# A change to a kernel

A Trainium2 kernel in raw Bass. Each change is traced through the code before it is run; then its result is given, and at the end why.

## The inputs

From the reference program:

~~~python
D_MODEL = 2048
BATCH = 1
SEQ = 256
DEPTH = 1
GRID_W = 64
CTX_LEN = 256
N_MIXERS = 3
N_MOD = 6
MLP_HIDDEN = 4 * D_MODEL
NORM_EPS = 1e-6
FNET_GROUPS = 8
FNET_GROUP_DIM = D_MODEL // FNET_GROUPS
HGRN_EXPAND = 128
HGRN_HEADS = D_MODEL // HGRN_EXPAND
HGRN_DK = HGRN_EXPAND
HGRN_DV = D_MODEL // HGRN_HEADS
HGRN_F = HGRN_HEADS * HGRN_DK
HGRN_CHUNK = 16
DIFF_HEAD_DIM = 128
DIFF_HEADS = D_MODEL // (2 * DIFF_HEAD_DIM)
DIFF_V_DIM = 2 * DIFF_HEAD_DIM
Q_BLOCK = 128
ROPE_BASE = 10000.0
F32 = jnp.float32
CHUNK = 64
HEAD_DIM = 128
N_HEADS_SB = 8
N_HEADS_FOX = 8
W_SB = N_HEADS_SB * HEAD_DIM
W_FOX = N_HEADS_FOX * HEAD_DIM
MIX_WIDTH = W_SB + W_FOX
IN_COLS = 3 * W_SB + 3 * W_FOX + N_HEADS_FOX
D_FF = 4 * D_MODEL
EPS = 1e-6
_drawn_inputs = setup_inputs
def setup_inputs(seed=0):
    out = dict(first_inputs(seed))
    for name, value in second_inputs(seed + 1).items():
        if name != "x":
            out[name + "_2"] = value
    return out
def setup_inputs(seed=0):
    import zlib
    import numpy as np
    out = dict(_drawn_inputs(seed))
    spreads = {}
    factors = {'b_mod': 3.573}
    for name, (base, spread) in spreads.items():
        noise = np.random.default_rng([zlib.crc32(name.encode()), seed]).standard_normal(out[name].shape)
        drawn = base * np.exp(spread * noise) if base else spread * noise
        out[name] = __import__('jax').numpy.asarray(drawn.astype(out[name].dtype))
    for name, factor in factors.items():
        out[name] = (out[name] * factor).astype(out[name].dtype)
    return out
~~~

## The kernel

This version passes the check below. Parts that the changes do not touch are left out, as marked.

~~~python
from collections import defaultdict
from contextlib import ExitStack, contextmanager
import numpy as np
import concourse.bass as bass
from concourse import mybir
P = 128
SEQ = 256
D = 2048
TT = SEQ // P
KT = D // P
CW = 512
NC = D // CW
HALVES = KT // 2
LEAD = 4
RAW = 4
QUARTERS = 4
HD = 128
HEADS = 8
GH = 4
GROUPS = 4
EPS = 1e-6
GROUP_DIM = 256
FG = D // GROUP_DIM
MASKED = -1e30
C_ID, C_GE, C_LE, C_ONE, C_SB, C_FOX = 0, 128, 256, 384, 512, 896
C_ALL = 1280
V_C, V_G0, V_G2, V_GA, V_GM, V_GO = (KT * i for i in range(6))
V_ALL = 6 * KT
GATE_AHEAD = 10
FNET_AFTER = range(2, 14)
SEQ_AHEAD = 5
SHIFT_AT = GATE_AHEAD + len(FNET_AFTER) - KT
MOD_AFTER = (2, 5, 8, 11, 14, 18, 22, 26)
MOD_LOOPS = KT // len(MOD_AFTER)
TURN_BANKS = (0, 1, 4, 5, 6, 7, 2, 3)
SLOTS = {5: (("z", 0),), 7: (("z", 1), ("mid", 0)), 10: (("z", 2), ("mid", 1), ("out", 0)),
         13: (("z", 3), ("mid", 2), ("out", 1)), 15: (("mid", 3), ("out", 2)), 18: (("out", 3),),
         21: (("turn", 0),), 23: (("turn", 1),)}
LAST_SLOTS = {0: (("z", 0),), 2: (("z", 1), ("mid", 0)), 4: (("z", 2), ("mid", 1), ("out", 0)),
              6: (("z", 3), ("mid", 2), ("out", 1)), 8: (("mid", 3), ("out", 2)), 9: (("out", 3),),
              11: (("turn", 0), ("turn", 1))}
OUT_ORDER = [(0, 0), (0, 1), (0, 2), (1, 0), (1, 1), (1, 2), (0, 3), (1, 3)] + \
            [(c, j) for c in (2, 3) for j in range(4)]
class Tally:
    def __init__(self):
        self.c = defaultdict(int)
        self.q, self.start, self.per = None, 0, {}
    def at(self, name, d=0):
        v = self.c[name] + d
        per = self.per.get(name, 0)
        return v if self.q is None or per == 0 else self.q * per + (v - self.start * per)
    def add(self, name, k=1):
        self.c[name] += k
    def arrived(self):
        v = 16 * (self.c["raw"] // RAW + 1)
        per = 16 * (self.per.get("raw", 0) // RAW)
        return v if self.q is None or per == 0 else self.q * per + (v - self.start * per)
    @contextmanager
    def loop(self, eng, start, stop, **per):
        before = dict(self.c)
        with eng.Fori(start, stop) as q:
            self.q, self.start, self.per = q, start, per
            yield q
        self.q, self.start, self.per = None, 0, {}
        for name in set(self.c) | set(per):
            one = self.c[name] - before.get(name, 0)
            assert one == per.get(name, 0), (name, one)
            self.c[name] = before.get(name, 0) + one * (stop - start)
def in_column(g, r):
    kind, part = divmod(g, 2)
    return kind * 3 * HEADS * HD + r * HEADS * HD + part * CW
def program(nc, x, c_in, w_mod, b_mod, norm_g, w_mlp_in, w_mlp_out, fnet_w, g_attn, w_in, b_f,
            g_out_sb, g_out_fox, w_out, g_mlp, w_up, w_down, g_final, consts, dft, select, out):
    dt = mybir.dt
    f32, f32r = dt.float32, dt.float32r
    ACT = mybir.ActivationFunctionType
    ALU = mybir.AluOpType
    AX = mybir.AxisListType
    ctx = ExitStack()
    with ctx:
        def sb(name, shape, dtype=f32):
            return ctx.enter_context(nc.sbuf_tensor(name, shape, dtype))
        def sem(name):
            return ctx.enter_context(nc.semaphore(name))
        raw = sb("raw", [P, RAW, 4 * CW])
# ... lines 86 to 99 left out
        cols = sb("cols", [P, V_ALL])
        silu_t = sb("silu_t", [P, 2 * KT])
        silu_c = sb("silu_c", [P, KT])
        mcol = sb("mcol", [P, 4 * KT])
        scale1 = sb("scale1", [P, KT])
        scale2 = sb("scale2", [P, KT])
# ... lines 106 to 123 left out
        ps = ctx.enter_context(nc.psum_tensor("ps", [P, 8, CW], f32))
        def lin(n):
            return ps[:, 2 * (n % 2):2 * (n % 2) + 2, :]
        def side(b):
            return ps[:, 4 + b, :]
        ident = cst[:, C_ID:C_ID + P]
        ones = cst[:, C_ONE:C_ONE + P]
        h_high, h_low = h_both[:, :, 0, :], h_both[:, :, 1, :]
        def mod_acc(v):
            return scr[:, 0:D] if v in (1, 3) else scr[:, D:2 * D]
        def seq_dft(g):
            g %= SEQ_AHEAD
            if g < 2:
                return grow[:, g * D // 2:(g + 1) * D // 2].rearrange("p (d n) -> p d n", d=2)
            return acc[:, :, (g - 2) * CW:(g - 1) * CW]
# ... lines 139 to 144 left out
        vv = grow[:, :].rearrange("p (b t n) -> p b t n", b=2, t=TT)
        stage = scr[:, 0:TT * CW].rearrange("p (t n) -> p t n", t=TT)
        heads = scr[:, TT * CW:2 * TT * CW].rearrange("p (t n) -> p t n", t=TT)
        normed = scr[:, 2 * TT * CW:3 * TT * CW].rearrange("p (t n) -> p t n", t=TT)
        sel = scr[0:HEADS, 3 * TT * CW:4 * TT * CW].rearrange("p (h n) -> p h n", h=HEADS)
        zs = extra[:, 0:768].rearrange("p (b n) -> p b n", b=2)
        ew = extra[:, 768:1536].rearrange("p (b n) -> p b n", b=2)
        negc = sb("negc", [HEADS, SEQ])
        raw_loaded = [sem(f"raw_loaded{i}") for i in range(RAW)]
        raw_used = sem("raw_used")
        high_ready = sem("high_ready")
        low_first = sem("low_first")
        half_used = sem("half_used")
        x_in, cst_in, dft_in, vec_in = sem("x_in"), sem("cst_in"), sem("dft_in"), sem("vec_in")
        grow_in, gate_in, sel_in = sem("grow_in"), sem("gate_in"), sem("sel_in")
        vec_turned, vec_ready = sem("vec_turned"), sem("vec_ready")
        act_link, vec_link, pool_link = sem("act_link"), sem("vec_link"), sem("pool_link")
        silu_exp, silu_ready = sem("silu_exp"), sem("silu_ready")
        acc_init = [sem(f"acc_init{v}") for v in range(6)]
        mod_read = sem("mod_read")
        mod_cols = sem("mod_cols")
        squared = sem("squared")
        ms_ready, sd_ready, rstd_ready = sem("ms_ready"), sem("sd_ready"), sem("rstd_ready")
        yn_ready = sem("yn_ready")
        seq_done, seq_taken = sem("seq_done"), sem("seq_taken")
        scaled, dft_done = sem("scaled"), sem("dft_done")
        dft_high, dft_low = sem("dft_high"), sem("dft_low")
        acc_zero = sem("acc_zero")
        summed = sem("summed")
        up_taken, up_ready = sem("up_taken"), sem("up_ready")
        t_posed, t_high, t_low = sem("t_posed"), sem("t_high"), sem("t_low")
        xn_ready, n_posed = sem("xn_ready"), sem("n_posed")
        n_scaled, n_high, n_low = sem("n_scaled"), sem("n_high"), sem("n_low")
        gated = sem("gated")
        x_updated = sem("x_updated")
        qkv_taken = sem("qkv_taken")
        a_posed, a_turned = sem("a_posed"), sem("a_turned")
        f_raw, f_high, f_low = sem("f_raw"), sem("f_high"), sem("f_low")
        f_rows, f_turned = sem("f_rows"), sem("f_turned")
        f_sum, f_exp, f_logit, f_ready = sem("f_sum"), sem("f_exp"), sem("f_logit"), sem("f_ready")
        c_sum, c_ready = sem("c_sum"), sem("c_ready")
        z_ready, z_taken, z_logs = sem("z_ready"), sem("z_taken"), sem("z_logs")
        mid_in, mid_ready, mid_taken = sem("mid_in"), sem("mid_ready"), sem("mid_taken")
# ... lines 188 to 196 left out
        def _(eng):
            t = Tally()
            def load(src, shape=None):
                slot = t.c["raw"] % RAW
                if t.c["raw"] >= RAW or t.q is not None:
                    eng.wait_ge(raw_used, t.at("raw", 1 - RAW))
                dst = raw[:, slot, :]
                if shape is not None:
                    dst = dst.rearrange("p (k n) -> p k n", k=4)
                eng.dma_start(dst, src).then_inc(raw_loaded[slot], 16)
                t.add("raw")
            def chunk(w, row, col):
                load(w[bass.ds(row, 4 * P), bass.ds(col, CW)].rearrange("(k p) n -> p k n", p=P), 4)
            def mod_tile(unit, kk):
                load(w_mod[bass.ds(kk * P, P), unit * D:(unit + 1) * D])
            eng.wait_ge(vec_in, 16 * 8)
            for i in range(RAW):
                mod_tile(0, i)
            for unit in range(2):
                with t.loop(eng, 1 if unit == 0 else 0, KT // RAW, raw=RAW) as q:
                    for i in range(RAW):
                        mod_tile(unit, q * RAW + i)
            for kk in range(GATE_AHEAD):
                mod_tile(2, kk)
            behind = [(2, kk) for kk in range(GATE_AHEAD, KT)] + [(3, kk) for kk in range(SHIFT_AT)]
# ... lines 222 to 230 left out
            def mlp_chunk(w1, w2, q, ch):
                step, j = divmod(ch, 4)
                if step < NC:
                    chunk(w1, j * 4 * P, q * D + step * CW)
                else:
                    chunk(w2, q * D + j * 4 * P, (step - NC) * CW)
# ... lines 237 to 270 left out
            for part in range(2):
                piece = slice(part * D // 2, (part + 1) * D // 2)
                for tt, ready in ((1, final_second), (0, final_first)):
                    eng.wait_ge(ready, part + 1)
                    eng.dma_start(outv[:, tt, piece], acc[:, tt, piece]).then_inc(out_done, 16)
            eng.wait_ge(out_done, 16 * 4)
        @block.gpsimd
        def _(eng):
            for v in range(6):
                if v >= 2:
                    eng.wait_ge(mod_read, v if v == 5 else v - 1)
                eng.memset(mod_acc(v), 0.0).then_inc(pool_link, 1)
                eng.wait_ge(pool_link, v + 1)
                eng.dma_start(mod_acc(v)[0:1, :], b_mod[0:1, v * D:(v + 1) * D]).then_inc(acc_init[v], 16)
                if v == 3:
                    eng.wait_ge(dft_done, FG)
# ... lines 287 to 295 left out
            eng.memset(acc[:, :, :], 0.0).then_inc(acc_zero, 1)
            eng.wait_ge(mod_read, 6)
            eng.wait_ge(n_posed, 2 * TT * NC)
            eng.dma_start(sel, select).then_inc(sel_in, 16)
# ... lines 300 to 302 left out
        def _(eng):
            t = Tally()
            def half(n, hh, high, low):
                slot = t.c["half"] % LEAD
                if t.c["half"] % 2 == 0:
                    t.add("chunk")
                    eng.wait_ge(low_first, t.at("chunk", 0))
                else:
                    t.add("raw")
                    eng.wait_ge(raw_used, t.at("raw", 0))
                for tt in range(TT):
                    for kk in range(2):
                        k = 2 * hh + kk
                        wh = w_high[:, slot, kk * CW:(kk + 1) * CW]
                        wl = w_low[:, slot, kk * CW:(kk + 1) * CW]
                        ah = high[:, k, tt * P:(tt + 1) * P]
                        al = low[:, k, tt * P:(tt + 1) * P]
                        dst = lin(n)[:, tt, :]
                        eng.matmul(dst, ah, wh, start=(k == 0), stop=False)
                        eng.matmul(dst, ah, wl, start=False, stop=False)
                        last = eng.matmul(dst, al, wh, start=False, stop=(k == KT - 1))
                last.then_inc(half_used, 1)
                t.add("half")
            def sum_partitions_to_columns(v, place):
                if place:
                    eng.wait_ge(mod_cols, t.c["mod_cols"])
                for j in range(KT):
                    last = eng.matmul(ps[:, 3, place * KT + j:place * KT + j + 1],
                                      mod_acc(v)[:, j * P:(j + 1) * P], ones[:, 0:1], start=True, stop=True)
                last.then_inc(mod_read, 1)
                t.add("mod_cols")
            def sum_partitions_to_rows(v):
                for j in range(NC):
                    last = eng.matmul(side(j), ones, mod_acc(v)[:, j * CW:(j + 1) * CW], start=True, stop=True)
                last.then_inc(mod_read, 1)
                t.add("mod_cols")
            def turn(dst, src):
                for b in range(4):
                    last = eng.transpose(dst[:, b * P:(b + 1) * P], src[:, b * P:(b + 1) * P], ident)
                return last
            def norm_turn(first, stop):
                for i in range(first, stop):
                    j, tt = divmod(i, TT)
                    t.add("norm")
                    eng.wait_ge(xn_ready, t.c["norm"])
                    turn(ps[:, TURN_BANKS[i], :], acc[:, tt, j * CW:(j + 1) * CW]).then_inc(n_posed, 1)
            def h_ready(hh):
                if hh % 2 == 0:
                    eng.wait_ge(n_low, t.c["norm"] - 6 + hh)
            def turn_hidden(tt, mods_read):
                if tt == 0:
                    eng.wait_ge(up_ready, t.at("up", 0))
                if t.c["t"] % (2 * NC):
                    eng.wait_ge(t_low, t.at("t", 0))
                elif mods_read:
                    eng.wait_ge(mod_cols, mods_read)
                turn(side(0), hidden[:, tt, :]).then_inc(t_posed, 1)
                t.add("t")
            def mlp(start, stop, mods=(), mods_read=0):
                def step(n, c, high, low, first):
                    for hh in range(HALVES):
                        first(hh)
                        half(n, hh, high, low)
                        if t.c["half"] % 2 == 0 and (4 * n + hh // 2) - 2 in mods:
                            t.add("raw")
                        if 1 <= n <= NC and hh in (1, 3):
                            turn_hidden(hh // 2, mods_read)
                with t.loop(eng, start, stop, half=64, chunk=32, raw=32 + len(mods), summed=NC, up=NC, t=2 * NC):
                    for c in range(NC):
                        if c < 2:
                            eng.wait_ge(summed, t.at("summed", c - 1))
                        else:
                            eng.wait_ge(up_taken, t.at("up", -1))
                        step(c, c, h_high, h_low, h_ready if c == 0 else lambda hh: None)
                        t.add("up")
                    for c in range(NC):
                        if c < 2:
                            eng.wait_ge(up_taken, t.at("up", c - 1))
                        else:
                            eng.wait_ge(summed, t.at("summed", -1))
                        def hidden_ready(hh):
                            if c == 0 and hh % 2 == 0:
                                eng.wait_ge(t_low, t.at("t", hh + 2 - 2 * NC) if hh < 6 else t.at("t", 0))
                        step(NC + c, c, u_high, u_low, hidden_ready)
                        t.add("summed")
# ... lines 388 to 393 left out
            def over_sequence(g):
                for d in range(2):
                    k = 2 * g + d
                    for tt in range(TT):
                        last = eng.matmul(side(2 * (g % 2) + d), acc[:, tt, k * P:(k + 1) * P],
                                          tables[:, tt, 0:2 * SEQ], start=(tt == 0), stop=(tt == 1))
                last.then_inc(seq_done, 1)
# ... lines 401 to 404 left out
            for v in range(2):
                t.add("raw", KT)
                eng.wait_ge(raw_used, t.c["raw"])
                sum_partitions_to_columns(v, v)
            for g in range(FG):
                eng.wait_ge(scaled, g + 1)
# ... lines 411 to 414 left out
                for e in range(2):
                    dst = lin(g)[:, 0, e * SEQ:(e + 1) * SEQ]
                    for d in range(2):
                        eng.matmul(dst, tables[:, d, e * P:(e + 1) * P], seq_dft(g)[:, d, 0:SEQ],
                                   start=(d == 0), stop=False)
                        last = eng.matmul(dst, tables[:, d, 2 * SEQ + e * P:2 * SEQ + (e + 1) * P],
                                          seq_dft(g)[:, d, SEQ:2 * SEQ], start=False, stop=(d == 1))
                last.then_inc(dft_done, 1)
            eng.wait_ge(dft_low, FG)
            t.add("raw", GATE_AHEAD)
            for c in range(NC):
                if c >= 2:
                    eng.wait_ge(summed, c - 1)
                for hh in range(HALVES):
                    half(c, hh, h_high, h_low)
                    ch = 4 * c + hh // 2
                    if hh % 2 and ch in FNET_AFTER:
                        t.add("raw")
                    if hh % 2 and ch == 10:
                        sum_partitions_to_rows(2)
                t.add("summed")
            t.add("raw", KT - SHIFT_AT)
            eng.wait_ge(raw_used, t.c["raw"])
            eng.wait_ge(summed, NC)
            sum_partitions_to_columns(3, 2)
            norm_turn(0, 7)
            t.add("raw", KT)
            eng.wait_ge(raw_used, t.c["raw"])
            sum_partitions_to_columns(4, 3)
            eng.wait_ge(mod_cols, 5)
            norm_turn(7, 8)
            mlp(0, MOD_LOOPS, MOD_AFTER)
            sum_partitions_to_rows(5)
            mlp(MOD_LOOPS, QUARTERS, mods_read=6)
            norm_turn(0, 8)
            def forget_logits():
                eng.wait_ge(f_low, 1)
                for k in range(KT):
                    piece = slice(k * HEADS, (k + 1) * HEADS)
                    both = h_both[:, k, :, :].rearrange("p e s -> p (e s)")
                    eng.matmul(side(2)[0:HEADS, :], wf_high[:, piece], both, start=(k == 0), stop=False)
                    last = eng.matmul(side(2)[0:HEADS, 0:SEQ], wf_low[:, piece], h_high[:, k, :],
                                      start=False, stop=(k == KT - 1))
                last.then_inc(f_sum, 1)
            def forget_turn():
                eng.wait_ge(f_rows, 1)
                for tt in range(TT):
                    last = eng.transpose(side(3)[:, tt * HEADS:(tt + 1) * HEADS], negc[:, tt * P:(tt + 1) * P],
                                         cst[0:HEADS, C_ID:C_ID + HEADS])
                last.then_inc(f_turned, 1)
            def forget_sums():
                eng.wait_ge(f_ready, 1)
                lf = [fl[:, tt * HEADS:(tt + 1) * HEADS] for tt in range(TT)]
                le, one = cst[:, C_LE:C_LE + P], ones
                eng.matmul(side(3)[0:HEADS, 0:SEQ], lf[0], cst[:, C_LE:C_LE + SEQ], start=True, stop=False)
                eng.matmul(side(3)[0:HEADS, P:SEQ], lf[1], le, start=False, stop=True)
                col = side(3)[:, SEQ:SEQ + 2 * HEADS]
                eng.matmul(col[:, 0:HEADS], le, lf[0], start=True, stop=True)
                eng.matmul(col[:, HEADS:2 * HEADS], one, lf[0], start=True, stop=False)
                eng.matmul(col[:, HEADS:2 * HEADS], le, lf[1], start=False, stop=True).then_inc(c_sum, 1)
            def scores(g, i):
                n = t.c["z"]
# ... lines 477 to 481 left out
                if g < 2:
                    eng.matmul(bank[:, 0:SEQ], k_h[:, 0:P], q_h, start=True, stop=True)
                    eng.matmul(bank[:, SEQ:384], k_h[:, P:SEQ], q_h[:, P:SEQ], start=True, stop=True)\
                       .then_inc(z_ready, 1)
                else:
# ... lines 487 to 489 left out
                    s_h = sel[:, GH * (g - 2) + i, :]
                    eng.matmul(bank[:, 0:P], q_h[:, 0:P], k_h[:, 0:P], start=True, stop=False)
                    eng.matmul(bank[:, 0:P], s_h, negc[:, 0:P], start=False, stop=True)
                    eng.matmul(bank[:, P:384], q_h[:, P:SEQ], k_h, start=True, stop=False)
                    eng.matmul(bank[:, P:384], s_h, negc[:, :], start=False, stop=True)\
                       .then_inc(z_ready, 1)
                t.add("z")
# ... lines 497 to 529 left out
            def turn_mixed(g, tt):
                if tt == 0:
                    eng.wait_ge(mixed_ready, g + 1)
                    eng.wait_ge(a_turned, min(4 * (g + 2), 4 * GROUPS))
                else:
                    eng.wait_ge(m_scaled, 2 * g + 1)
                turn(side(0), normed[:, tt, :]).then_inc(m_posed, 1)
            def attention(g, jobs):
                for job, i in jobs:
                    {"z": scores, "mid": middle, "out": weigh_values, "turn": turn_mixed}[job](g, i)
            def turn_qk(n, tt):
                g, r = divmod(n, 3)
                done = 4 * g + 2 * r + tt
                if tt == 0:
                    eng.wait_ge(qkv_taken, n + 1)
                if done:
                    eng.wait_ge(a_turned, done)
                if r == 0 and tt == 0 and g >= 2:
                    eng.wait_ge(m_scaled, 2 * (g - 1))
                turn(side(0), stage[:, tt, :]).then_inc(a_posed, 1)
# ... lines 550 to 585 left out
        def _(eng):
            t = Tally()
            def link(ins):
                ins.then_inc(act_link, 1)
                t.add("link")
                eng.wait_ge(act_link, t.at("link", 0))
            def high_part():
                h = t.c["high"]
                slot = t.c["raw"] % RAW
                if h % 2 == 0:
                    eng.wait_ge(raw_loaded[slot], t.arrived())
                if h >= LEAD or t.q is not None:
                    eng.wait_ge(half_used, t.at("high", 1 - LEAD))
                eng.activation(w_high[:, h % LEAD, :], raw[:, slot, (h % 2) * 2 * CW:(h % 2 + 1) * 2 * CW],
                               ACT.Copy).then_inc(high_ready, 1)
                t.add("high")
                if h % 2:
                    t.add("raw")
            def square_sum(src, column):
                if t.c["squared"] or t.q is not None:
                    eng.wait_ge(squared, t.at("squared", 0))
                t.add("squared")
                eng.activation(junk[:, :], src, ACT.Square, accum_out=ssq[:, column:column + 1])\
                   .then_inc(squared, 1)
            def step_squares(target, c, done):
                eng.wait_ge(summed, done)
                for tt in range(TT):
                    square_sum(target[:, tt, c * CW:(c + 1) * CW], tt * NC + c)
            def root():
                t.add("root")
                eng.wait_ge(ms_ready, t.c["root"])
                eng.activation(sd[:, :], ms[:, :], ACT.Sqrt).then_inc(sd_ready, 1)
            def scale_turned(i, scale, shift):
                j = i // TT
                t.add("norm")
                eng.wait_ge(n_posed, t.c["norm"])
                if t.c["norm"] > 2:
                    eng.wait_ge(n_low, t.c["norm"] - 2)
                for b in range(4):
                    k = 4 * j + b
                    src, dst = ps[:, TURN_BANKS[i], b * P:(b + 1) * P], turned[:, i % 2, b * P:(b + 1) * P]
                    if shift is None:
                        last = eng.activation(dst, src, ACT.Copy, scale=scale[:, k:k + 1])
                    else:
                        last = eng.activation(dst, src, ACT.Identity, scale=scale[:, k:k + 1],
                                              bias=shift[:, k:k + 1])
                last.then_inc(n_scaled, 1)
            def residual_squares():
                for i in range(TT * NC):
                    tt, j = divmod(i, NC)
                    t.add("x_updated")
                    eng.wait_ge(x_updated, t.c["x_updated"])
                    square_sum(xs[:, tt, j * CW:(j + 1) * CW], i)
            def mlp_body(target, mods=(), ahead=True):
                for y in range(64):
                    if y < 60 or ahead:
# ... lines 642 to 672 left out
            eng.wait_ge(vec_ready, 1)
            eng.activation(silu_t[:, 0:KT], cols[:, V_C:V_C + KT], ACT.Exp, scale=-1.0).then_inc(silu_exp, 1)
            eng.wait_ge(x_in, 16)
            for i in range(TT * NC):
# ... lines 677 to 688 left out
            eng.wait_ge(seq_taken, SEQ_AHEAD)
            eng.wait_ge(mod_cols, 2)
            def scale_and_shift(g):
                if g >= SEQ_AHEAD:
                    eng.wait_ge(seq_done, g + 1)
                    eng.wait_ge(dft_done, g - SEQ_AHEAD + 1)
                for d in range(2):
                    k = 2 * g + d
                    dst = seq_dft(g)[:, d, :]
                    ins = eng.activation(dst, dst if g < SEQ_AHEAD else side(2 * (g % 2) + d), ACT.Copy,
                                         scale=scale1[:, k:k + 1])
                link(ins)
                for d in range(2):
# ... lines 702 to 706 left out
            for g in range(FG):
                if g + 1 < FG:
                    scale_and_shift(g + 1)
                eng.wait_ge(dft_done, g + 1)
                eng.activation(h_high[:, 2 * g:2 * g + 2, :],
                               lin(g)[:, 0, :].rearrange("p (e s) -> p e s", e=2), ACT.Copy).then_inc(dft_high, 1)
            t.add("raw", 2 * KT + GATE_AHEAD)
            def fnet_high():
                high_part()
                if t.c["high"] % 2 == 0 and t.c["high"] // 2 - 1 in FNET_AFTER:
                    t.add("raw")
            for _ in range(LEAD):
                fnet_high()
            for y in range(NC * HALVES):
                if y < NC * HALVES - LEAD:
                    fnet_high()
                if y % HALVES == 7:
                    t.add("done", 8)
                    t.add("summed")
                    step_squares(acc, y // HALVES, t.c["summed"])
            t.add("raw", KT - SHIFT_AT + KT)
            root()
            residual_squares()
            root()
            eng.wait_ge(mod_cols, 5)
            for i in range(TT * NC):
                scale_turned(i, scale2, mcol[:, 2 * KT:3 * KT])
                if i % 2:
                    high_part()
            with t.loop(eng, 0, MOD_LOOPS, high=64, raw=32 + len(MOD_AFTER), t=2 * NC, done=64, up=NC, summed=NC,
                        squared=TT * NC):
                mlp_body(acc, MOD_AFTER)
            for q in range(MOD_LOOPS, QUARTERS):
                mlp_body(acc)
            root()
            residual_squares()
            root()
            for i in range(TT * NC):
                scale_turned(i, cols[:, V_GA:V_GA + KT], None)
            def take_qkv(n):
                g, r = divmod(n, 3)
                t.add("done", 8)
                eng.wait_ge(half_used, t.c["done"])
                if r < 2:
                    if n:
                        eng.wait_ge(a_posed, 4 * g + 2 * r)
                    eng.activation(stage, lin(n), ACT.Copy, scale=(float(HD) ** -0.5 if r == 0 else 1.0))\
                       .then_inc(qkv_taken, 1)
# ... lines 755 to 758 left out
            def forget_high():
                eng.wait_ge(f_raw, 48)
                eng.activation(wf_high[:, :], wf[:, :], ACT.Copy).then_inc(f_high, 1)
            def forget_gate():
                eng.wait_ge(f_logit, 1)
                link(eng.activation(fe[:, :], fl[:, :], ACT.Abs))
                link(eng.activation(fe[:, :], fe[:, :], ACT.Exp, scale=-1.0))
                eng.activation(fe[:, :], fe[:, :], ACT.Ln, bias=1.0).then_inc(f_exp, 1)
# ... lines 767 to 782 left out
            def take_middle(g, i):
                n = t.c["mid"]
                t.add("mid")
                if n >= 2:
                    eng.wait_ge(o_ready, n - 1)
                if g < 2:
                    eng.wait_ge(mid_taken, n + 1)
                    eng.activation(probs[:, n % 2, :], ew[:, n % 2, :], ACT.Exp).then_inc(probs_ready, 1)
                else:
                    eng.wait_ge(mid_ready, n + 1)
                    eng.activation(probs[:, n % 2, :], side(2)[:, 0:384], ACT.Copy).then_inc(probs_ready, 1)
            def head_root(g, i):
                if i == 3:
                    eng.wait_ge(hms_ready, g + 1)
                    eng.activation(hsd[:, :], hms[:, :], ACT.Sqrt).then_inc(hsd_ready, 1)
            def take_mixed(g, tt):
                eng.wait_ge(m_posed, 2 * g + tt + 1)
                if 2 * g + tt:
                    eng.wait_ge(m_low, 2 * g + tt)
                for b in range(4):
                    k = V_GO + 4 * g + b
                    last = eng.activation(fin[:, b * P:(b + 1) * P], side(0)[:, b * P:(b + 1) * P],
                                          ACT.Copy, scale=cols[:, k:k + 1])
                last.then_inc(m_scaled, 1)
            def attention(g, jobs):
                for job, i in jobs:
                    {"z": score_logs, "mid": take_middle, "out": head_root, "turn": take_mixed}[job](g, i)
# ... lines 810 to 828 left out
            for i in range(TT * NC):
                scale_turned(i, cols[:, V_GM:V_GM + KT], None)
            with t.loop(eng, 0, QUARTERS - 1, high=64, raw=32, t=2 * NC, done=64, up=NC, summed=NC,
                        squared=TT * NC):
                mlp_body(xs)
# ... lines 834 to 836 left out
            eng.wait_ge(final_gained, NC)
            for part in range(2):
                piece = acc[:, 0, part * D // 2:(part + 1) * D // 2]
                eng.activation(piece, piece, ACT.Copy, scale=rstd[:, 0:1]).then_inc(final_first, 1)
        @block.vector
        def _(eng):
            t = Tally()
            def link(ins):
                ins.then_inc(vec_link, 1)
                t.add("link")
                eng.wait_ge(vec_link, t.at("link", 0))
            def low_part():
                h = t.c["low"]
                slot = t.c["raw"] % RAW
                piece = slice((h % 2) * 2 * CW, (h % 2 + 1) * 2 * CW)
                eng.wait_ge(high_ready, t.at("low", 1))
                eng.tensor_tensor(w_low[:, h % LEAD, :], raw[:, slot, piece], w_high[:, h % LEAD, :].bitcast(f32),
                                  ALU.subtract).then_inc(raw_used if h % 2 else low_first, 1)
                t.add("low")
                if h % 2:
                    t.add("raw")
            def mod_tile(v, kk):
                slot = t.c["raw"] % RAW
                eng.wait_ge(raw_loaded[slot], t.arrived())
                if t.c["raw"]:
                    eng.wait_ge(raw_used, t.at("raw", 0))
                eng.scalar_tensor_tensor(out=mod_acc(v), in0=raw[:, slot, :], scalar=silu_c[:, bass.ds(kk, 1)],
                                         in1=mod_acc(v), op0=ALU.mult, op1=ALU.add).then_inc(raw_used, 1)
                t.add("raw")
            def mod_columns(v, place):
                eng.wait_ge(mod_read, v + 1)
                col = mcol[:, place * KT:(place + 1) * KT]
                src = ps[:, 3, place * KT:(place + 1) * KT]
                if place == 0:
                    link(eng.tensor_copy(col, src))
                    eng.tensor_scalar(shift1[:, :], col, float(SEQ), None, ALU.mult).then_inc(mod_cols, 1)
                elif place == 2:
                    eng.tensor_copy(col, src).then_inc(mod_cols, 1)
                else:
                    dst, gain = (scale1, V_G0) if place == 1 else (scale2, V_G2)
                    eng.scalar_tensor_tensor(out=dst[:, :], in0=src, scalar=1.0, in1=cols[:, gain:gain + KT],
                                             op0=ALU.add, op1=ALU.mult).then_inc(mod_cols, 1)
            def mod_rows(v, loads):
                eng.wait_ge(mod_read, v + 1)
                eng.wait_ge(grow_in, 16 * loads)
                for j in range(NC):
                    piece = grow[:, j * CW:(j + 1) * CW]
                    ins = eng.tensor_tensor(piece, side(j), piece, ALU.mult)
                return ins
            def mean_square():
                t.add("root")
                eng.wait_ge(squared, t.c["squared"])
                link(eng.tensor_reduce(ms[:, :], ssq[:, :].rearrange("p (t c) -> p t c", t=TT), AX.X, ALU.add))
                eng.tensor_scalar(ms[:, :], ms[:, :], 1.0 / D, EPS, ALU.mult, ALU.add).then_inc(ms_ready, 1)
            def invert():
                eng.wait_ge(sd_ready, t.c["root"])
                eng.reciprocal(rstd[:, :], sd[:, :]).then_inc(rstd_ready, 1)
                eng.wait_ge(rstd_ready, t.c["root"])
            def gate(c):
                eng.wait_ge(squared, t.c["squared"])
                if t.c["gated"]:
                    eng.wait_ge(gated, t.c["gated"])
                piece = acc[:, :, c * CW:(c + 1) * CW]
                row = grow[:, c * CW:(c + 1) * CW].unsqueeze(1).to_broadcast([P, TT, CW])
                eng.tensor_tensor(piece, piece, row, ALU.mult).then_inc(gated, 1)
                t.add("gated")
            def update(i):
                tt, j = divmod(i, NC)
                piece = xs[:, tt, j * CW:(j + 1) * CW]
                if i == 0:
                    eng.wait_ge(gated, t.c["gated"])
                eng.scalar_tensor_tensor(out=piece, in0=acc[:, tt, j * CW:(j + 1) * CW], scalar=rstd[:, tt:tt + 1],
                                         in1=piece, op0=ALU.mult, op1=ALU.add).then_inc(x_updated, 1)
                t.add("squared")
                t.add("updated")
            def normalize(i):
                j, tt = divmod(i, TT)
                piece = slice(j * CW, (j + 1) * CW)
                if i == 0 and t.c["updated"]:
                    eng.wait_ge(x_updated, t.c["updated"])
                eng.tensor_scalar(acc[:, tt, piece], xs[:, tt, piece], rstd[:, tt:tt + 1], None, ALU.mult)\
                   .then_inc(xn_ready, 1)
            def split_h(i):
                j, tt = divmod(i, TT)
                t.add("norm")
                src = turned[:, i % 2, :].rearrange("p (b n) -> p b n", b=4)
                high = h_high[:, 4 * j:4 * j + 4, tt * P:(tt + 1) * P]
                eng.wait_ge(n_scaled, t.c["norm"])
                eng.tensor_copy(high, src).then_inc(n_high, 1)
                eng.wait_ge(n_high, t.c["norm"])
                eng.tensor_tensor(h_low[:, 4 * j:4 * j + 4, tt * P:(tt + 1) * P], src, high.bitcast(f32),
                                  ALU.subtract).then_inc(n_low, 1)
            def norm():
                mean_square()
                invert()
                for i in range(TT * NC):
                    normalize(i)
                for i in range(TT * NC):
                    split_h(i)
            def add_step(target, n, c):
                eng.wait_ge(half_used, t.at("done", 0))
                piece = (acc if target is None else target)[:, :, c * CW:(c + 1) * CW]
                if target is None:
                    eng.tensor_copy(piece, lin(n)).then_inc(summed, 1)
                else:
                    eng.tensor_tensor(piece, lin(n), piece, ALU.add).then_inc(summed, 1)
                t.add("summed")
                t.add("squared", TT)
            def gain(c):
                eng.wait_ge(summed, t.at("summed", 0))
                row = grow[:, c * CW:(c + 1) * CW].unsqueeze(1).to_broadcast([P, TT, CW])
                eng.tensor_tensor(acc[:, :, c * CW:(c + 1) * CW], xs[:, :, c * CW:(c + 1) * CW], row, ALU.mult)\
                   .then_inc(final_gained, 1)
            def mlp_body(target, q=0, mods=(), ahead=True, after=None):
                for y in range(64):
                    if y < 60 or ahead:
                        low_part()
                        if t.c["low"] % 2 == 0 and (y // 2) in mods:
                            mod_tile(5, q * len(mods) + mods.index(y // 2))
                    c, hh = divmod(y, HALVES)
                    if 1 <= c <= NC and hh in (1, 3):
# ... lines 958 to 969 left out
                        after(c - 1 - NC)
                if after is not None:
                    after(NC - 1)
            eng.wait_ge(vec_turned, 1)
            eng.tensor_copy(cols[:, :], side(0)[:, 0:V_ALL]).then_inc(vec_ready, 1)
            eng.wait_ge(silu_exp, 1)
            eng.wait_ge(vec_ready, 1)
            link(eng.tensor_scalar(silu_t[:, KT:2 * KT], silu_t[:, 0:KT], 1.0, None, ALU.add))
            link(eng.reciprocal(silu_t[:, 0:KT], silu_t[:, KT:2 * KT]))
            link(eng.tensor_tensor(silu_c[:, :], silu_t[:, 0:KT], cols[:, V_C:V_C + KT], ALU.mult))
            eng.wait_ge(acc_init[0], 16)
            for i in range(2 * RAW):
                mod_tile(0, i)
                if i == 2 * RAW - 2:
                    t.add("squared", TT * NC)
                    mean_square()
            invert()
            with t.loop(eng, 2, KT // RAW, raw=RAW) as q:
                for i in range(RAW):
                    mod_tile(0, q * RAW + i)
            eng.wait_ge(acc_init[1], 16)
            for i in range(RAW):
                mod_tile(1, i)
                if i == 1:
                    mod_columns(0, 0)
            with t.loop(eng, 1, KT // RAW, raw=RAW) as q:
                for i in range(RAW):
                    mod_tile(1, q * RAW + i)
            eng.wait_ge(acc_init[2], 16)
            for i in range(GATE_AHEAD):
                mod_tile(2, i)
                if i == 0:
                    mod_columns(1, 1)
                g = i - (GATE_AHEAD - FG)
                if g >= 0:
                    eng.wait_ge(dft_high, g + 1)
                    eng.tensor_tensor(h_low[:, 2 * g:2 * g + 2, :],
                                      lin(g)[:, 0, :].rearrange("p (e s) -> p e s", e=2),
                                      h_high[:, 2 * g:2 * g + 2, :].bitcast(f32), ALU.subtract).then_inc(dft_low, 1)
            behind = [(2, kk) for kk in range(GATE_AHEAD, KT)] + [(3, kk) for kk in range(KT)]
            def next_tile():
                v, kk = behind.pop(0)
                if kk == 0:
                    eng.wait_ge(acc_init[v], 16)
                mod_tile(v, kk)
            for y in range(-LEAD, NC * HALVES):
                if y < NC * HALVES - LEAD:
                    low_part()
                    ch = t.c["low"] // 2 - 1
                    if t.c["low"] % 2 == 0 and ch in FNET_AFTER:
                        next_tile()
                elif y < NC * HALVES - 1:
                    next_tile()
                if y < 0:
                    continue
                c, hh = divmod(y, HALVES)
                if hh == 7:
                    t.add("done", 8)
                    add_step(None, c, c)
                if y == 2 * 10 + 3:
                    mod_rows(2, 1).then_inc(mod_cols, 1)
                    eng.wait_ge(mod_cols, 3)
                if y in (25, 27):
                    gate((y - 25) // 2)
            behind += [(4, kk) for kk in range(KT)]
            left = len(behind)
            for i in range(left):
                next_tile()
                if i == 0:
                    gate(NC - 2)
                elif i == 1:
                    gate(NC - 1)
                    mean_square()
                elif i == 2:
                    invert()
                elif 3 <= i < 11:
                    update(i - 3)
                elif i == 12:
                    mean_square()
                elif i == 13:
                    invert()
                if 13 <= i < 17:
                    for piece in range(TT):
                        normalize(TT * (i - 13) + piece)
                if i == left - KT + 1:
                    mod_columns(3, 2)
            mod_columns(4, 3)
            for i in range(TT * NC):
                split_h(i)
                if i % 2:
                    low_part()
            eng.wait_ge(acc_init[5], 16)
            eng.wait_ge(acc_zero, 1)
            with t.loop(eng, 0, MOD_LOOPS, low=64, raw=32 + len(MOD_AFTER), t=2 * NC, done=64, squared=TT * NC,
                        summed=NC) as q:
                mlp_body(acc, q, MOD_AFTER)
            mod_rows(5, 2).then_inc(mod_cols, 1)
            for q in range(MOD_LOOPS, QUARTERS - 1):
                mlp_body(acc)
            eng.wait_ge(mod_cols, 6)
            mlp_body(acc, after=gate)
            mean_square()
            invert()
            for i in range(TT * NC):
                update(i)
            norm()
            def forget_low():
                eng.wait_ge(f_high, 1)
                eng.tensor_tensor(wf_low[:, :], wf[:, :], wf_high[:, :].bitcast(f32), ALU.subtract)\
                   .then_inc(f_low, 1)
            def forget_rows():
                eng.wait_ge(f_sum, 1)
                link(eng.tensor_copy(negc[:, :], side(2)[0:HEADS, 0:SEQ]))
                eng.tensor_tensor(negc[:, :], side(2)[0:HEADS, SEQ:2 * SEQ], negc[:, :], ALU.add)\
                   .then_inc(f_rows, 1)
            def forget_logit():
                eng.wait_ge(f_turned, 1)
                eng.tensor_tensor(fl[:, :], side(3)[:, 0:TT * HEADS], bf[:, :], ALU.add).then_inc(f_logit, 1)
            def forget_gate():
                eng.wait_ge(f_exp, 1)
                eng.scalar_tensor_tensor(out=fl[:, :], in0=fl[:, :], scalar=0.0, in1=fe[:, :],
                                         op0=ALU.min, op1=ALU.subtract).then_inc(f_ready, 1)
            def forget_sums():
                eng.wait_ge(c_sum, 1)
                eng.tensor_scalar(negc[:, :], side(3)[0:HEADS, 0:SEQ], -1.0, None, ALU.mult)
                eng.tensor_copy(csum[:, :], side(3)[:, SEQ:SEQ + TT * HEADS]).then_inc(c_ready, 1)
            def turned_qk(n, tt):
                g, r = divmod(n, 3)
                t.add("a")
                eng.wait_ge(a_posed, t.c["a"])
                dst = (qT, kT)[r][:, g % 2, :, tt * P:(tt + 1) * P]
                eng.tensor_copy(dst, side(0).rearrange("p (h n) -> p h n", h=GH)).then_inc(a_turned, 1)
            def mask_scores(g, i):
                n = t.c["z"]
# ... lines 1104 to 1120 left out
            def keep_logs(g, i):
                n = t.c["z"] - 1
                if g < 2:
                    e = ew[:, n % 2, :]
                    eng.wait_ge(z_logs, n + 1)
                    eng.scalar_tensor_tensor(out=e, in0=zs[:, n % 2, :], scalar=0.0, in1=e, op0=ALU.max,
                                             op1=ALU.add).then_inc(mid_in, 1)
            def take_middle(g, i):
                n = t.c["mid"]
                t.add("mid")
                eng.wait_ge(mid_ready, n + 1)
                if g < 2:
                    eng.tensor_tensor(ew[:, n % 2, :], zs[:, n % 2, :], side(2)[:, 0:384], ALU.subtract)\
                       .then_inc(mid_taken, 1)
            def take_out(g, i):
# ... lines 1136 to 1150 left out
                if i == GH - 1:
# ... lines 1152 to 1157 left out
                    link(eng.tensor_reduce(hms[:, :], flat, AX.X, ALU.add))
                    eng.tensor_scalar(hms[:, :], hms[:, :], 1.0 / HD, EPS, ALU.mult, ALU.add).then_inc(hms_ready, 1)
                    eng.wait_ge(hsd_ready, g + 1)
                    link(eng.reciprocal(hrs[:, :], hsd[:, :]))
                    eng.tensor_tensor(flat, src, hrs[:, :].unsqueeze(2).to_broadcast([P, TT * GH, HD]), ALU.mult)\
                       .then_inc(mixed_ready, 1)
            def take_mixed(g, tt):
                src = fin[:, :].rearrange("p (b n) -> p b n", b=4)
                high = u_high[:, 4 * g:4 * g + 4, tt * P:(tt + 1) * P]
                eng.wait_ge(m_scaled, 2 * g + tt + 1)
                eng.tensor_copy(high, src).then_inc(m_high, 1)
                eng.wait_ge(m_high, 2 * g + tt + 1)
                eng.tensor_tensor(u_low[:, 4 * g:4 * g + 4, tt * P:(tt + 1) * P], src, high.bitcast(f32),
                                  ALU.subtract).then_inc(m_low, 1)
            def attention(g, jobs):
                for job, i in jobs:
                    {"z": mask_scores, "mid": take_middle, "out": take_out, "turn": take_mixed}[job](g, i)
                for job, i in jobs:
                    if job == "z":
                        keep_logs(g, i)
# ... lines 1178 to 1210 left out
            for part in range(2):
                piece = acc[:, 1, part * D // 2:(part + 1) * D // 2]
                eng.tensor_scalar(piece, piece, rstd[:, 1:2], None, ALU.mult).then_inc(final_second, 1)
def shape_constants():
    i, j = np.arange(P)[:, None], np.arange(P)[None, :]
# ... lines 1216 to 1227 left out
def kernel(x, c, ctx, c_ctx, w_mod, b_mod, norm_g, w_mlp_in, w_mlp_out, fnet_w_out, hgrn_w_in, hgrn_lb,
# ... lines 1229 to 1243 left out
    for name, a in given:
        arrays[f"in_{name}"] = a
        args.append(nc.dram_tensor(f"in_{name}", a.shape, mybir.dt.from_np(a.dtype), kind="ExternalInput").ap())
    args.append(nc.dram_tensor("out_x", (SEQ, D), mybir.dt.float32, kind="ExternalOutput").ap())
# ... lines 1248 to 1251 left out
~~~

## The check

Each version is built for the chip and then run in the instruction-level simulator with its race detector on. The run must end, and the outputs must be finite and agree with the reference within bounds. A version can fail by a data race, a semaphore race, a deadlock, NaN or inf, wrong values, a read of memory that it has not written, or a refusal by the build. The simulator fills memory that was never written with NaN and refuses most reads of bytes that still belong to an earlier tile. The race detector takes semaphore waits and drains, with what follows from them, as order. Queue order serves between TensorE's matmuls and transposes, except in the row-tile case below; on another engine it does not order a compute instruction's write after an earlier compute instruction's read, whatever the distance. It also counts as data races, when nothing orders them, two engines on one PSUM bank and 32-partition quadrant, reads included; two matmuls from different row tiles of one tiling mode into one bank and quadrant; and two Pool instructions in which different Q7 cores both read or both write the same 16 partitions, the cores being counted from each operand's start partition. A wait on an engine's compute instruction covers its earlier compute instructions. Most reads of SBUF or PSUM bytes last written under another tensor's name are refused, padding included.

## Change 1, to the kernel above

~~~diff
--- before.py
+++ after.py
@@ -26,7 +26,7 @@
 C_ALL = 1280
 V_C, V_G0, V_G2, V_GA, V_GM, V_GO = (KT * i for i in range(6))
 V_ALL = 6 * KT
-GATE_AHEAD = 10
+GATE_AHEAD = 15
 FNET_AFTER = range(2, 14)
 SEQ_AHEAD = 5
 SHIFT_AT = GATE_AHEAD + len(FNET_AFTER) - KT
@@ -163,6 +163,7 @@
         acc_init = [sem(f"acc_init{v}") for v in range(6)]
         mod_read = sem("mod_read")
         mod_cols = sem("mod_cols")
+        part_summed, part_read, part_cols = sem("part_summed"), sem("part_read"), sem("part_cols")
         squared = sem("squared")
         ms_ready, sd_ready, rstd_ready = sem("ms_ready"), sem("sd_ready"), sem("rstd_ready")
         yn_ready = sem("yn_ready")
@@ -330,6 +331,17 @@
                     last = eng.matmul(ps[:, 3, place * KT + j:place * KT + j + 1],
                                       mod_acc(v)[:, j * P:(j + 1) * P], ones[:, 0:1], start=True, stop=True)
                 last.then_inc(mod_read, 1)
+                t.add("mod_cols")
+            def sum_scale_2_by_quarters():
+                for part in range(4):
+                    if part < 3:
+                        eng.wait_ge(part_summed, part + 1)
+                    else:
+                        eng.wait_ge(raw_used, t.c["raw"])
+                    for j in range(4 * part, 4 * part + 4):
+                        last = eng.matmul(ps[:, TURN_BANKS[4 + part], j:j + 1],
+                                          mod_acc(4)[:, j * P:(j + 1) * P], ones[:, 0:1], start=True, stop=True)
+                    last.then_inc(part_read if part < 3 else mod_read, 1)
                 t.add("mod_cols")
             def sum_partitions_to_rows(v):
                 for j in range(NC):
@@ -437,12 +449,16 @@
             eng.wait_ge(raw_used, t.c["raw"])
             eng.wait_ge(summed, NC)
             sum_partitions_to_columns(3, 2)
-            norm_turn(0, 7)
+            norm_turn(0, 4)
+            eng.wait_ge(mod_cols, 4)
             t.add("raw", KT)
-            eng.wait_ge(raw_used, t.c["raw"])
-            sum_partitions_to_columns(4, 3)
-            eng.wait_ge(mod_cols, 5)
-            norm_turn(7, 8)
+            sum_scale_2_by_quarters()
+            for i in range(4, 8):
+                if i < 7:
+                    eng.wait_ge(part_cols, i - 3)
+                else:
+                    eng.wait_ge(mod_cols, 5)
+                norm_turn(i, i + 1)
             mlp(0, MOD_LOOPS, MOD_AFTER)
             sum_partitions_to_rows(5)
             mlp(MOD_LOOPS, QUARTERS, mods_read=6)
@@ -728,8 +744,10 @@
             root()
             residual_squares()
             root()
-            eng.wait_ge(mod_cols, 5)
+            eng.wait_ge(mod_cols, 4)
             for i in range(TT * NC):
+                if i % 2 == 0:
+                    eng.wait_ge(part_cols, i // 2 + 1) if i < 6 else eng.wait_ge(mod_cols, 5)
                 scale_turned(i, scale2, mcol[:, 2 * KT:3 * KT])
                 if i % 2:
                     high_part()
@@ -873,8 +891,7 @@
                 elif place == 2:
                     eng.tensor_copy(col, src).then_inc(mod_cols, 1)
                 else:
-                    dst, gain = (scale1, V_G0) if place == 1 else (scale2, V_G2)
-                    eng.scalar_tensor_tensor(out=dst[:, :], in0=src, scalar=1.0, in1=cols[:, gain:gain + KT],
+                    eng.scalar_tensor_tensor(out=scale1[:, :], in0=src, scalar=1.0, in1=cols[:, V_G0:V_G0 + KT],
                                              op0=ALU.add, op1=ALU.mult).then_inc(mod_cols, 1)
             def mod_rows(v, loads):
                 eng.wait_ge(mod_read, v + 1)
@@ -988,17 +1005,17 @@
                 for i in range(RAW):
                     mod_tile(0, q * RAW + i)
             eng.wait_ge(acc_init[1], 16)
-            for i in range(RAW):
+            for i in range(2 * RAW):
                 mod_tile(1, i)
-                if i == 1:
+                if i == 2 * RAW - 1:
                     mod_columns(0, 0)
-            with t.loop(eng, 1, KT // RAW, raw=RAW) as q:
+            with t.loop(eng, 2, KT // RAW, raw=RAW) as q:
                 for i in range(RAW):
                     mod_tile(1, q * RAW + i)
             eng.wait_ge(acc_init[2], 16)
             for i in range(GATE_AHEAD):
                 mod_tile(2, i)
-                if i == 0:
+                if i == 2:
                     mod_columns(1, 1)
                 g = i - (GATE_AHEAD - FG)
                 if g >= 0:
@@ -1011,7 +1028,10 @@
                 v, kk = behind.pop(0)
                 if kk == 0:
                     eng.wait_ge(acc_init[v], 16)
-                mod_tile(v, kk)
+                if (v, kk) == (4, KT - 1):
+                    last_scale_tile()
+                else:
+                    mod_tile(v, kk)
             for y in range(-LEAD, NC * HALVES):
                 if y < NC * HALVES - LEAD:
                     low_part()
@@ -1031,6 +1051,17 @@
                     eng.wait_ge(mod_cols, 3)
                 if y in (25, 27):
                     gate((y - 25) // 2)
+            def last_scale_tile():
+                slot = t.c["raw"] % RAW
+                eng.wait_ge(raw_loaded[slot], t.arrived())
+                eng.wait_ge(raw_used, t.c["raw"])
+                for part in range(4):
+                    piece = slice(part * CW, (part + 1) * CW)
+                    sums = mod_acc(4)[:, piece]
+                    eng.scalar_tensor_tensor(out=sums, in0=raw[:, slot, piece], scalar=silu_c[:, KT - 1:KT],
+                                             in1=sums, op0=ALU.mult, op1=ALU.add)\
+                       .then_inc(part_summed if part < 3 else raw_used, 1)
+                t.add("raw")
             behind += [(4, kk) for kk in range(KT)]
             left = len(behind)
             for i in range(left):
@@ -1053,7 +1084,12 @@
                         normalize(TT * (i - 13) + piece)
                 if i == left - KT + 1:
                     mod_columns(3, 2)
-            mod_columns(4, 3)
+            for part in range(4):
+                piece = slice(part * KT // 4, (part + 1) * KT // 4)
+                eng.wait_ge(part_read, part + 1) if part < 3 else eng.wait_ge(mod_read, 5)
+                eng.scalar_tensor_tensor(out=scale2[:, piece], in0=ps[:, TURN_BANKS[4 + part], piece], scalar=1.0,
+                                         in1=cols[:, V_G2:V_G2 + KT][:, piece], op0=ALU.add, op1=ALU.mult)\
+                   .then_inc(part_cols if part < 3 else mod_cols, 1)
             for i in range(TT * NC):
                 split_h(i)
                 if i % 2:
~~~

### Trace

1. The hunks, in order.
 - `GATE_AHEAD` 10 to 15. This moves `SHIFT_AT`, the raw counts and the DFT index on Vector.
 - New semaphores `part_summed`, `part_read`, `part_cols`.
 - New PE function `sum_scale_2_by_quarters`: reads `mod_acc(4)`, writes columns j of banks `TURN_BANKS[4..7]` = 6, 7, 2, 3.
 - The PE order around it: turns 0..3, wait `mod_cols` 4, quarters, turns 4..7 each behind a wait.
 - Scalar waits before `scale_turned`.
 - `mod_columns` loses its scale2 branch.
 - `mod_columns(0, 0)` moves to after tile (1,7), `mod_columns(1, 1)` to after tile (2,2).
 - `next_tile` sends (4,15) to new `last_scale_tile`.
 - Four Vector writes of `scale2` quarters.

2. Constants. `SHIFT_AT` = 15+12-16 = 11. Sync's `behind` is (2,15) plus (3,0)..(3,10), which is 12 entries, as `FNET_AFTER` has 12. The raw total before scale 2's tiles is 32+15+16+12+5 = 80; formerly 32+10+16+12+10 = 80. Scalar starts chunks at raw 47: slot 3, target 16*(11+1) = 192. Slot 3 holds loads 3, 7, ..., 47, which is 12 loads, so 192 is exact. Sync lines 222 to 230 are left out; they place the later tiles and are not guessed at. The later loops start from the same totals as before.

3. Moved `mod_columns(0, 0)`. Tiles (1,0)..(1,7) take raw 16..23, then it waits `mod_read` 1. PE gives that after `raw_used` 16. Can PE be stuck? `sum_partitions_to_columns(1, 1)` waits `raw_used` 32 and then `mod_cols` 1, both given by Vector with no need of PE beyond `mod_read` 1. The loop now runs from 2 to 4 with `raw=RAW`: at q=2, `at` gives 2*4+(24-8) = 24, and at q=3 it gives 28. `arrived` gives 2*16+(112-32) = 112, the seventh load of slot 0 (loads 0, 4, ..., 24). The counts agree.

4. Moved `mod_columns(1, 1)`. It waits `mod_read` 2 after tile (2,2). `acc_init[2]` needs Pool's `mod_read` 1 only. Scalar's `wait_ge(mod_cols, 2)` is met before Vector's first `dft_high` wait, because g = i-7 and reaches 0 at i=7. At i=14, g=7, so all eight h_low pieces are made. Does sync depend on this? Load 47 needs `raw_used` 44, that is tile 43 = (2,11), whose predecessors need only `dft_high` up to 4, and Scalar's DFT work precedes its first chunk. No cycle appears in the printed lines.

5. FNet phase on Vector. `next_tile` runs 12 times at chunks 2..13, giving (2,15), (3,0)..(3,10), then at y = 28, 29, 30, giving (3,11)..(3,13). Tile (3,0) waits `acc_init[3]`, which Pool gives after `mod_read` 2, before its own `dft_done` wait. Row sums of unit 2 on PE come after chunk 10, behind `raw_used` counts that include (2,15) from chunk 2. `mod_rows(2, 1)` at y=23 is unchanged.

6. The tail loop. `behind` has (3,14), (3,15) and 16 tiles of unit 4, so `left` = 18. i=0,1: gates and squares. i=2: tile (4,0), with `acc_init[4]` resting on `mod_read` 3, then invert. i=3: update 0, then `left - KT + 1` = 3, so `mod_columns(3, 2)` waits `mod_read` 4. PE reaches it through `raw_used` 80 (tile (3,15), issued at i=1), `summed` 4 and `mod_cols` 3. No cycle. i=13..16: the eight `normalize` calls. i=17: (4,15). All planned steps fit below 18.

7. `last_scale_tile` is defined after `next_tile` but before the loop that first reaches (4,15); the earlier loop never pops a unit 4 entry. It waits `raw_used` 95, so the previous tile's write of `mod_acc(4)` is complete. Its four pieces are disjoint 512-column ranges. The last one increments `raw_used` to 96, and a wait on it covers the earlier three, so sync may refill the slot. The operands are SBUF fp32, as in `mod_tile`.

8. PE quarters. Part 0 waits `part_summed` 1 and reads columns 0..511, exactly piece 0. Part 3 waits `raw_used` 96 (t.c 80+16) and reads 1536..2047. Vector may be writing the next piece meanwhile: other bytes.

9. Who last held the target banks? Banks 6 and 7: Vector's `mod_rows(2, 1)`, covered by the `mod_cols` 3 wait inside `sum_partitions_to_columns(3, 2)`. Bank 2: `lin(3)`, read by `add_step`, covered by `summed` 4. Bank 3: the same, plus unit 3's columns read by `mod_columns(3, 2)`, covered by the new `eng.wait_ge(mod_cols, 4)`. Each matmul has start and stop True and a single product, so cleared written-bits harm nothing; the Trainium skill says that clearing leaves the data.

10. Does a turn overwrite sums not yet read? Turn 4 writes bank 6 after `part_cols` 1, turn 5 bank 7 after 2, turn 6 bank 2 after 3, turn 7 bank 3 after `mod_cols` 5. Vector reads each bank after `part_read` 1, 2, 3 or `mod_read` 5, while PE is writing a different one. Scalar reads banks only after `n_posed`, starting at banks 0, 1, 4, 5. The bank x quadrant rule holds for all three engines.

11. Scalar reads `scale2[:, k]` with k = 4*(i//2)+b. i=0 waits `part_cols` 1 (columns 0..3); i=2 waits 2; i=4 waits 3; i=6 waits `mod_cols` 5 (columns 12..15). Vector's pieces are 0:4, 4:8, 8:12, 12:16. The shift in `mcol` columns 32..47 is covered by `mod_cols` 4. `cols` was ready long before.

12. Cycles among these: Vector issues all four quarter writes before `split_h(0)`; beyond `mod_cols` 4, which Vector gives at i=3, PE needs only `part_summed` and `raw_used` for the sums, and turns 0..3 need `xn_ready`, already issued by i=16. Closed.

13. Does Pool act too early? `mod_read` 5 now implies four turns, formerly seven. Memset of `mod_acc(5)` clobbers `mod_acc(4)` only, and the counted matmul is the last of the quarters, PE completing in order. The memset of `acc` needs all eight turns; `mod_read` 5 formerly covered just seven, so it could not have been its guard. The lines before it (287 to 295) are left out.

14. Semaphore values: each new semaphore has one incrementing engine and reaches 3. `mod_cols` still goes 4, 5, 6, all from Vector; `mod_read` likewise from PE. PE's tally adds one for the quarters, so it is 5 before unit 5.

15. Weighing: no fault was found. The riskiest access is the transposes over banks that hold the quarter sums, above all bank 3, closed by `wait_ge(part_cols, i - 3)` and `wait_ge(mod_cols, 5)`, with `wait_ge(mod_cols, 4)` before part 3. The unseen sync and Pool lines leave some doubt. The forecast is that it passes.

Verdict before the run: it passes the check (chance of passing: 88 in 100).

### Result

The version passed the check.

## Why change 1 passed

A near version failed with a data race:

~~~text
PsumBankConflict: PSUM bank conflict (core 0): DVE READ(ps) and the earlier PE WRITE(ps) both use PSUM bank 3, partitions 0-31, and nothing orders them: the earlier instruction is PE instruction #573 and engine DVE is only synchronized with PE instructions through #565.
Prior Instruction I-1998 :  PE Matmult out=[dt.float32@ps_set+1595:[[4096, 128], [1, 1]]] in=[dt.float32@cst_set+384:[[1280, 128], [1, 1]], dt.float32@scr_set+3456:[[4096, 128], [1, 128]]] start_tensor_calc=True stop_tensor_calc=True tile_size=(128, 128) tile_position=(0, 0)  update:S[part_read]++1
[cut]
~~~

From that version to this one:

~~~diff
--- before.py
+++ after.py
@@ -334,5 +334,4 @@
                 t.add("mod_cols")
             def sum_scale_2_by_quarters():
-                eng.wait_ge(mod_cols, t.c["mod_cols"])
                 for part in range(4):
                     if part < 3:
@@ -341,5 +340,5 @@
                         eng.wait_ge(raw_used, t.c["raw"])
                     for j in range(4 * part, 4 * part + 4):
-                        last = eng.matmul(ps[:, 3, 3 * KT + j:3 * KT + j + 1],
+                        last = eng.matmul(ps[:, TURN_BANKS[4 + part], j:j + 1],
                                           mod_acc(4)[:, j * P:(j + 1) * P], ones[:, 0:1], start=True, stop=True)
                     last.then_inc(part_read if part < 3 else mod_read, 1)
@@ -451,9 +450,14 @@
             eng.wait_ge(summed, NC)
             sum_partitions_to_columns(3, 2)
-            norm_turn(0, 7)
+            norm_turn(0, 4)
+            eng.wait_ge(mod_cols, 4)
             t.add("raw", KT)
             sum_scale_2_by_quarters()
-            eng.wait_ge(mod_cols, 5)
-            norm_turn(7, 8)
+            for i in range(4, 8):
+                if i < 7:
+                    eng.wait_ge(part_cols, i - 3)
+                else:
+                    eng.wait_ge(mod_cols, 5)
+                norm_turn(i, i + 1)
             mlp(0, MOD_LOOPS, MOD_AFTER)
             sum_partitions_to_rows(5)
@@ -1084,5 +1088,5 @@
                 piece = slice(part * KT // 4, (part + 1) * KT // 4)
                 eng.wait_ge(part_read, part + 1) if part < 3 else eng.wait_ge(mod_read, 5)
-                eng.scalar_tensor_tensor(out=scale2[:, piece], in0=ps[:, 3, 3 * KT:4 * KT][:, piece], scalar=1.0,
+                eng.scalar_tensor_tensor(out=scale2[:, piece], in0=ps[:, TURN_BANKS[4 + part], piece], scalar=1.0,
                                          in1=cols[:, V_G2:V_G2 + KT][:, piece], op0=ALU.add, op1=ALU.mult)\
                    .then_inc(part_cols if part < 3 else mod_cols, 1)
~~~

The easiest place to break is the overlap of Vector's quarter reads with PE's later quarter sums. Vector reads quarter 0 after `part_read` 1 while PE may already be writing quarters 1, 2 and 3.

The passing version gives each quarter its own bank, `ps[:, TURN_BANKS[4 + part], j:j + 1]`, banks 6, 7, 2 and 3. The new `eng.wait_ge(mod_cols, 4)` orders those writes after Vector's read of unit 3's columns in bank 3. Each later transpose waits `part_cols` 1, 2, 3 or `mod_cols` 5 before it reuses its bank.

The near version put all quarters in bank 3, columns 48 to 63. Its message names a matmul at `ps_set+1595`: 3*512 + 48 + 11, so column 11 of quarter 2, reading `scr_set+3456` = 2048 + 11*128. That is #573. Vector was ordered only through #565, eight matmuls or two quarters earlier, the end of quarter 0. The DVE reader is therefore likely the quarter 0 `scalar_tensor_tensor`. Disjoint columns do not help.

The check's text and the message give the deciding rule: two engines on one PSUM bank and 32-partition quadrant need an order. The Trainium skill's PSUM page states the same hazard for the chip. The kernel on a chip: not run.

The trace in hindsight. The forecast was right. Steps 8 to 10 decided it: disjoint SBUF pieces, a free bank for each quarter, and a wait before each transpose. The recount agrees: raw totals of 80 and 96, target 192, 18 tiles in the tail loop, `mod_cols` 4, 5, 6. Step 2 left sync's lines 222 to 230 open and step 13 left Pool's lines 287 to 295 open; step 13 only inferred that another wait guards the memset of `acc`. The pass settles both doubts for the simulator.

To carry over. When one PSUM sum is split so that another engine reads early parts while TensorE writes later ones, check that the parts lie in different banks (or quadrants), and that each bank's old reader and its next writer are ordered by waits.
